# A change to a kernel

A Trainium2 kernel in raw Bass. Each change is traced through the code before it is run; then its result is given, and at the end why.

## The inputs

From the reference program:

~~~python
D_MODEL = 2048
BATCH = 1
SEQ = 256
DEPTH = 1
GRID_W = 64
WIN_H = 8
WIN_W = 16
Q_BLOCK = 128
HEAD_DIM = 128
NA_WIDTH = D_MODEL // 2
NA_HEADS = NA_WIDTH // HEAD_DIM
SSM_WIDTH = D_MODEL // 4
SSM_CH = 16
SSM_GROUPS = SSM_WIDTH // SSM_CH
SSM_STATE = 64
MEM_WIDTH = D_MODEL // 4
MEM_HEADS = 4
MEM_HEAD_DIM = MEM_WIDTH // MEM_HEADS
N_MEM = 256
MIX_WIDTH = NA_WIDTH + SSM_WIDTH + MEM_WIDTH
IN_WIDTH = 3 * NA_WIDTH + SSM_WIDTH + MEM_WIDTH
D_FF = 4 * D_MODEL
EPS = 1e-6
DT_MIN = 1e-3
DT_MAX = 1e-1
LAM_RE_MAX = -1e-4
_first_inputs = first_inputs
_narrow_inputs = first_inputs
HEAD_DIM_2 = 64
GROUP_HEADS = 8
GROUP_WIDTH = GROUP_HEADS * HEAD_DIM_2
N_GROUPS = 4
MIX_WIDTH_2 = N_GROUPS * GROUP_WIDTH
D_FF_2 = 4 * D_MODEL
NEG_INF = -1e30
BIG = 1e9
MLA_Q_RANK = 384
MLA_KV_RANK = 128
MLA_NOPE = 64
MLA_ROPE = 32
MLA_V = HEAD_DIM_2
ROPE_THETA = 10000.0
NSA_KV_HEADS = 2
NSA_KV_WIDTH = NSA_KV_HEADS * HEAD_DIM_2
NSA_CMP_LEN = 32
NSA_CMP_STRIDE = 16
NSA_TOP_N = 8
def setup_inputs(seed=0):
    out = dict(first_inputs(seed))
    for name, value in second_inputs(seed + 1).items():
        if name != "x":
            out[name + "_2"] = value
    return out
def setup_inputs(seed=0):
    import zlib
    import numpy as np
    out = dict(_drawn_inputs(seed))
    spreads = {}
    factors = {'ssm_lam_re': 64.0,
     'b_glu': 3.181,
     'mla_q_norm_2': 8.0,
     'mla_kv_norm_2': 3.906,
     'fox_b_f_2': 23.344,
     'nsa_cmp_pos_2': 3.379,
     'swa_sinks_2': 8.0,
     'ssm_b_re': 3.49,
     'ssm_b_im': 3.377,
     'ssm_c_re': 3.415,
     'ssm_c_im': 3.537}
    for name, (base, spread) in spreads.items():
        noise = np.random.default_rng([zlib.crc32(name.encode()), seed]).standard_normal(out[name].shape)
        drawn = base * np.exp(spread * noise) if base else spread * noise
        out[name] = __import__('jax').numpy.asarray(drawn.astype(out[name].dtype))
    for name, factor in factors.items():
        out[name] = (out[name] * factor).astype(out[name].dtype)
    return out
~~~

## The kernel

This version passes the check below. Parts that the changes do not touch are left out, as marked.

~~~python
import concourse.bass as bass
from concourse import mybir
from contextlib import ExitStack
import numpy as np
S = 256
P = 128
TT = S // P
D = 2048
KT = D // P
DFF = 4 * D
FT = DFF // P
EPS = 1e-6
NEG = -1e30
GRID_W, WIN_H, WIN_W = 64, 8, 16
RPB_W = 2 * WIN_W - 1
RPB_H = 2 * WIN_H - 1
NA_HEADS, NA_D = 8, 128
MEM_HEADS, MEM_D = 4, 128
GROUPS, CH, ST = 32, 16, 64
# ... lines 20 to 22 left out
HEADS, HD = 8, 64
# ... lines 24 to 30 left out
SPLIT = 2
SLOT = 2048
HALF = SLOT // 2
SK = SLOT // 512
GAINS = [("mix_pre", 16), ("mem", 16), ("out", 16), ("post", 16), ("mlp_pre", 16), ("mlp_post", 16),
         ("b_glu", 4), ("ssm_d", 4), ("attn2", 16), ("mla_q", 3), ("mla_kv", 1), ("group", 16),
         ("mlp2", 16), ("final", 16), ("b_f", 1), ("sinks", 8)]
GCOL = {}
for _n, _w in GAINS:
    GCOL[_n] = sum(w for n, w in GAINS if n in GCOL)
# ... lines 41 to 53 stand in the diff
SPLIT_OF = {}
for _n, _k, _s, _ in STREAM:
    for _j in range(_k if _s else 0):
        SPLIT_OF[SLOT0[_n] + _j] = SPLIT0[_n] + _j
# ... lines 58 to 98 left out
        self.eng, self.sem, self.book, self.n = eng, sem, book, 0
    def did(self, ins, *name):
        ins.then_inc(self.sem, 1)
        self.n += 1
        if name:
            self.book[name] = self.n
    def own(self):
        self.eng.wait_ge(self.sem, self.n)
def program(nc, A, out, seen, book):
# ... lines 108 to 112 left out
    with ctx:
        def sem(name):
            return ctx.enter_context(nc.semaphore(name))
        def place(name, a, cols, dt=f32):
# ... lines 117 to 120 left out
        wh_t, wl_t = over("w_high", 8192, SPLIT * SLOT), over("w_low", 12288, SPLIT * SLOT)
# ... lines 122 to 126 left out
        region = place("region", 32768, 18784)
        ident, ones, gains = place("ident", 51552, P), place("ones", 51680, S), place("gains", 51936, NG)
        rinv, st = place("rinv", 52120, 4 * S), place("small_stats", 53144, 40)
        ps = ctx.enter_context(nc.psum_tensor("ps", [P, 8, 512], f32))
        t5_dram = nc.dram_tensor("t5_table", (2 * HEADS, P, 2 * S), f32, kind="Internal")
        def tiles(t, a, n, w=S):
            return t[:, a:a + n * w].rearrange("p (t s) -> p t s", s=w)
        xres, xn, mix = tiles(xres_t, 0, KT), tiles(xn_t, 0, KT), tiles(mix_t, 0, KT)
        xh, xl, mixh = tiles(xh_t, 0, KT), tiles(xl_t, 0, KT), tiles(mixh_t, 0, KT)
        def R(a, n, w=S):
            return tiles(region, a, n, w)
        def gain(name, i=0):
            c = GCOL[name] + i
            return gains[:, c:c + 1]
# ... lines 141 to 149 left out
        decay, t1b, turns = mix[:, 0:4], mix[:, 4:8], mix[:, 12:16]
        decay_f = mix_t[:, 0:1024]
        na_bias = R(14592, 8, 512)
        na_mask = scratch[:, 7168:7680]
# ... lines 154 to 159 stand in the diff
        hot, t5mask, t5tab = (region[:, 17040 + 512 * i:17552 + 512 * i] for i in range(3))
        sq_, sk_ = R(6144, 4), region[:, 7168:7424]
        small0, kpe = region[:, 7424:7680], region[:, 7680:7936]
        nq, nk, nv = R(7936, 4), R(8960, 4), R(9984, 2, 384)
# ... lines 164 to 190 left out
        pe_done, act_done, dve_done, pool_done = sem("pe_done"), sem("act_done"), sem("dve_done"), sem("pool_done")
        slot_loaded = [sem(f"slot{i}_loaded") for i in range(RING)]
        rounded = sem("rounded")
# ... lines 194 to 200 stand in the diff
        ssm_loaded, na_loaded = sem("ssm_loaded"), sem("na_loaded")
        blk2_loaded, t5_in, t5_out, t5_loaded = sem("blk2_loaded"), sem("t5_in"), sem("t5_out"), sem("t5_loaded")
        out_written = sem("out_written")
        block = ctx.enter_context(nc.Block())
        def at(*name):
            return seen[name] if seen is not None else 1
        def accs(name, k=0):
            a = 2 * ((ACC0[name] + k) % 2)
# ... lines 209 to 214 stand in the diff
            return dict(qs=qs, ks=ks, bias=bias, scale=scale, v=v, mix_tile=mix_tile, base=base, hd=hd, probs=probs,
                        probTs=probTs, n=nkeys, sink=sink, gate=gate, extra=extra, first=first, last=last,
                        keys=[P * (t + 1) if causal_ else nkeys for t in range(TT)])
# ... lines 218 to 228 left out
        for h in range(HEADS):
            units.append(unit(sq_[grp(h), h % 4], sk_[grp(h), :], near_tiles(HEADS + h), HD ** -0.5,
                              lambda kt, h=h: nv[:, kt, 256 + 64 * (h // 4):320 + 64 * (h // 4)],
                              12 + h // 2, 64 * (h % 2), HD, prob2, probT2, sink=h))
        for h in range(HEADS):
            for b in range(3):
                if b == 0:
                    cb = near(h, slice(CMP_LEN - 1, S, CMP_STRIDE))
                    units.append(unit(nq[grp(h), h % 4], kcmp[grp(h), :], cb, HD ** -0.5,
                                      lambda kt, h=h: vcmp[:, 64 * (h // 4):64 * (h // 4) + 64],
                                      8 + h // 2, 64 * (h % 2), HD, prob2, probT2, nkeys=NCMP, gate=3 * h,
                                      first=True, last=False))
                else:
                    units.append(unit(nq[grp(h), h % 4], nk[grp(h), 1 + b], near_tiles(h), HD ** -0.5,
                                      lambda kt, h=h, b=b: nv[:, kt, 128 * (b - 1) + 64 * (h // 4):128 * (b - 1) + 64 * (h // 4) + 64],
                                      8 + h // 2, 64 * (h % 2), HD, prob2, probT2, gate=3 * h + b,
                                      first=False, last=b == 2))
        for h in range(HEADS):
            units.append(unit(fq[half(h), h // 2], fk[half(h), h // 2], causal_tiles, HD ** -0.5,
                              lambda kt, h=h: fv[:, kt, 64 * h:64 * h + 64],
# ... lines 249 to 276 left out
        def split_slot(t, k):
            return t[:, (k % SPLIT) * SLOT:(k % SPLIT + 1) * SLOT]
# ... lines 279 to 297 left out
            def rows(w, c0, width, kt0, n=SK):
                return w[kt0 * P:(kt0 + n) * P, c0:c0 + width].rearrange("(k p) c -> p k c", p=P)
# ... lines 300 to 353 left out
        GAINS_OF = {"mlp": "mlp_pre"}
        @block.tensor
        def _(pe):
# ... lines 357 to 372 left out
            def wide3(acc, wh, wl, xh_, xl_, first, done, cols=4):
                for c in range(cols):
                    o, h = acc[:, c], wh[:, P * c:P * c + P]
                    nc.tensor.matmul(o, h, xh_, start=(first and c % 2 == 0), stop=False, skip_group_check=True)
                    nc.tensor.matmul(o, h, xl_, start=False, stop=False, skip_group_check=True)
                    last = nc.tensor.matmul(o, wl[:, P * c:P * c + P], xh_, start=False, stop=done, skip_group_check=True)
                return last
# ... lines 380 to 390 left out
            def group(name, x, form="wide", width=512, between=()):
                acc_free(name)
                for j in range(KT // SK):
                    n, w = take()
                    w = w[:, 0:SK * width].rearrange("p (k c) -> p k c", k=SK)
                    for k in range(SK):
                        kt = SK * j + k
# ... lines 398 to 404 left out
            def group3(name, norm_name, h, l, form="wide", width=512, sk=SK):
                acc_free(name)
                cols = width // P
                for j in range(KT // sk):
                    k = SPLIT_OF[SLOT0[name] + j]
                    for c in range(sk // 4):
                        pe.wait_ge(dve_done, at(norm_name, "out", j * sk // 4 + c))
                    pe.wait_ge(split_ready, 2 * (k + 1))
                    wh, wl = (split_slot(t, k)[:, 0:sk * width].rearrange("p (k c) -> p k c", k=sk) for t in (wh_t, wl_t))
                    for q in range(sk):
                        kt = sk * j + q
                        a = (wh[:, q], wl[:, q], h[:, kt], l[:, kt], kt == 0, kt == KT - 1)
                        last = wide3(acc4(name), *a, cols=cols) if form == "wide" else tall3(accs(name), *a, n=width)
                    last.then_inc(split_used, 1)
                    state["n"] += 1
            def up(name, norm_name):
                k0, a0 = SPLIT0[name], ACC0[name]
# ... lines 422 to 436 stand in the diff
                with pe.Fori(1, FF1_ITERS) as i:
                    body(i)
# ... lines 439 to 445 stand in the diff
                        if norm_name is None:
                            kt = j
                            if j % 4 == 0:
                                pe.wait_ge(chunk_ready, i * 2 + (CHUNK0[name] + j // 4 + 1))
                        else:
# ... lines 451 to 460 stand in the diff
                        body(i, False)
                else:
# ... lines 463 to 480 stand in the diff
                    pe.wait_ge(dve_done, at("yev", i - 1))
                d, jt = i // 4, i % 4
                x = ut[:, jt] if d == 0 else ut[:, jt, ::-1]
# ... lines 484 to 498 left out
            def attention(which):
                lo, hi = RANGE[which]
                def score(i):
                    x = units[i]
                    n = x["n"]
                    if i - 2 >= lo:
                        pe.wait_ge(dve_done, at("scaled", i - 2))
                    o = scores_ps(i, n)
                    for t in range(TT):
# ... lines 508 to 511 left out
                        if ex is not None:
                            b = 64 * (ex % 2)
                            col = ident[b:b + 8, b + ex:b + ex + 1]
# ... lines 515 to 560 left out
            for part, src in enumerate((bt[2], bt[3])):
                src = src.rearrange("p t s -> p (t s)")
# ... lines 563 to 566 left out
            first = state["n"]
            due = {first + (7 * i) // 2: i for i in range(CHUNKS)}
            def ssm_steps(n):
                if n + 1 in due and due[n + 1]:
                    ssm_y(due[n + 1] - 1)
                if n in due:
                    if due[n] == 0:
                        pe.wait_ge(act_done, at("bbarT"))
                        pe.wait_ge(act_done, at("evac", "u"))
# ... lines 576 to 590 left out
            pe.wait_ge(act_done, at("evac", "qm"))
            pe.wait_ge(dve_done, at("yev", CHUNKS - 1))
            attention("1")
# ... lines 594 to 605 stand in the diff
                    pe.wait_ge(t5_in, 32)
                    m.did(nc.tensor.matmul(ps[0:2 * HEADS, 6, :], rinv[0:BUCKETS, S:S + 2 * HEADS], hot[0:BUCKETS, :],
                                           start=True, stop=True), "t5_table")
# ... lines 609 to 645 left out
            pe.wait_ge(act_done, at("evac", "small"))
# ... lines 647 to 657 left out
            pe.wait_ge(dve_done, at("mlan", "sumread"))
# ... lines 659 to 661 left out
            pe.wait_ge(act_done, at("gates"))
            pe.wait_ge(dve_done, at("ready2"))
            pe.wait_ge(act_done, at("evac", "mv"))
            attention("2")
# ... lines 666 to 674 stand in the diff
            def square(name, src, dst, parts=None, ready=None):
                for c in (range(src.shape[1] // 4) if parts is None else parts):
                    if ready is not None:
                        ready(c)
                    m.did(nc.scalar.activation(dst[:, 4 * c:4 * c + 4], src[:, 4 * c:4 * c + 4], ACT.Square), name, "sq", c)
            def high(name, h, x=mix):
# ... lines 681 to 695 stand in the diff
                if k >= SPLIT:
                    act.wait_ge(split_used, i * BODY + (k - SPLIT + 1))
                for h in range(2):
                    r = slice(cols // 2 * h, cols // 2 * (h + 1))
                    nc.scalar.activation(split_slot(wh_t, k)[:, r], ring_slot(n)[:, r], ACT.Copy).then_inc(rounded, 1)
            def root(name, groups):
                act.wait_ge(dve_done, at(name, "rec"))
                r = rinv[:, 0:groups * S]
                m.did(nc.scalar.activation(r, r, ACT.Sqrt), name, "rinv")
            def acc_done(name):
                last = SLOT0[name] + dict((n, k) for n, k, *_ in STREAM)[name] - 1
                if last in SPLIT_OF:
                    act.wait_ge(split_used, SPLIT_OF[last] + 1)
                else:
                    act.wait_ge(pe_done, at("acc", name))
            def evac(name, dst, src=None, bias=None):
                acc_done(name)
                src = acc4(name) if src is None else src
                nc.scalar.activation(dst, src, ACT.Copy).then_inc(acc_freed, 1)
                act.wait_ge(acc_freed, ACC0[name] + 1)
                m.own()
                m.did(nc.scalar.activation(st[:, 36:37], onec, ACT.Copy), "evac", name)
            def evac_hidden(name, g, i=0):
                act.wait_ge(split_used, i * BODY + (SPLIT0[name] + 4 * (g + 1)))
                act.wait_ge(small_loaded, 32)
                nc.scalar.activation(cut(hid_f, i, 1024 * g, 2048, 1024), accs(name, g).rearrange("p b c -> p (b c)"),
                                     ACT.Relu).then_inc(acc_freed, 1)
# ... lines 723 to 732 left out
                body(0, True)
                with act.Fori(1, FF1_ITERS) as i:
                    body(i)
# ... lines 736 to 765 stand in the diff
                    x = units[i]
                    n = x["n"]
                    act.wait_ge(dve_done, at("max", i))
# ... lines 769 to 776 left out
                def turned(i):
                    x = units[i]
                    act.wait_ge(pe_done, at("turned", i))
                    if i - 2 >= lo:
                        act.wait_ge(pe_done, at("value", i - 2))
                    w = min(P, x["n"])
                    kt, t0, c = turned_tiles(x)[-1]
                    c += S - P * t0
                    m.did(nc.scalar.activation(x["probTs"][0:w, i % 2, 0:c], ps[0:w, (6, 2)[i % 2], 0:c], ACT.Copy), "probT", i)
                def outs(i):
# ... lines 787 to 789 left out
                    act.wait_ge(pe_done, at("value", i))
# ... lines 791 to 858 left out
            for c in range(4):
# ... lines 860 to 862 left out
                else:
                    last.then_inc(acc_freed, 1)
            act.wait_ge(acc_freed, ACC0["glu"] + 1)
# ... lines 866 to 868 left out
            act.wait_ge(pe_done, at("y", CHUNKS - 1))
            act.dma_start(na_mask, A["na_mask"]).then_inc(na_loaded, 16)
            rpb = A["na_rpb"]
            for r in range(S // GRID_W):
                for rk in range(S // GRID_W):
                    src = bass.AP(rpb.tensor, (rk - r + WIN_H - 1) * RPB_W + WIN_W - 1, [[NA_HEADS * RPB_H * RPB_W - 1, GRID_W], [RPB_H * RPB_W, NA_HEADS], [1, GRID_W]])
                    c0 = S * (r // 2) + GRID_W * rk
                    act.dma_start(na_bias[64 * (r % 2):64 * (r % 2) + 64, :, c0:c0 + GRID_W], src).then_inc(na_loaded, 16)
# ... lines 877 to 879 left out
            act.wait_ge(pe_done, at("value", U1 - 1))
            square("outn", mix, xo)
            round_slot("wout1", 0)
            round_slot("wout1", 1)
            root("outn", 3)
# ... lines 885 to 903 stand in the diff
            act.dma_start(hot, A["t5"][:, 0:512]).then_inc(t5_in, 16)
            act.dma_start(rinv[0:BUCKETS, S:S + 2 * HEADS], A["rel"]).then_inc(t5_in, 16)
            act.dma_start(t5mask, A["t5"][:, 512:1024]).then_inc(blk2_loaded, 16)
            act.dma_start(region[:, 13824:14976], A["block2"]).then_inc(blk2_loaded, 16)
            act.dma_start(region[:, 16144:16400], A["cmp_w2"]).then_inc(blk2_loaded, 16)
            act.dma_start(region[:, 16976:17040], A["cmp_pos"]).then_inc(blk2_loaded, 16)
# ... lines 910 to 912 left out
            act.wait_ge(dve_done, at("attn2", "out", 3))
            evac("mla_c", mix[:, 0:4])
            act.wait_ge(dve_done, at("t5_masked"))
            act.dma_start(t5_dram.ap(), t5tab[0:2 * HEADS, :].unsqueeze(1).to_broadcast([2 * HEADS, P, 2 * S])).then_inc(t5_out, 16)
            act.wait_ge(t5_out, 16)
            src = bass.AP(t5_dram.ap().tensor, P - 1, [[2 * S - 1, P], [2 * S * P, 2 * HEADS], [1, 384]])
            act.dma_start(t5, src).then_inc(t5_loaded, 16)
# ... lines 920 to 961 left out
            act.wait_ge(pe_done, at("acc", "cmpv"))
# ... lines 963 to 967 left out
            act.wait_ge(pe_done, at("gates_turned"))
# ... lines 969 to 972 left out
            act.wait_ge(pe_done, at("value", len(units) - 1))
            square("group", mix, xo)
            round_slot("wout2", 0)
            round_slot("wout2", 1)
            root("group", 4)
# ... lines 978 to 989 stand in the diff
            m = Marks(pool, pool_done, book)
            MAGIC = 12582912.0
            pool.wait_ge(dve_done, at("frac"))
            pool.wait_ge(ssm_loaded, 64)
            pool.wait_ge(split_used, SPLIT0["memv"] + 4)
            pool.wait_ge(dve_done, at("bbar"))
            time = iota.unsqueeze(1).to_broadcast([P, 4, S])
            for i in range(CHUNKS):
                col = lambda k: ssm[k][:, 4 * i:4 * i + 4].unsqueeze(2).to_broadcast([P, 4, S])
                if i:
                    pool.wait_ge(act_done, at("tables", i - 1))
# ... lines 1001 to 1012 left out
        @block.vector
        def _(dve):
            m = Marks(dve, dve_done, book)
# ... lines 1016 to 1057 stand in the diff
                    dve.wait_ge(rounded, i * (2 * BODY) + (2 * k + h + 1))
                    r = slice(cols // 2 * h, cols // 2 * (h + 1))
                    V.tensor_tensor(split_slot(wl_t, k)[:, r], ring_slot(n)[:, r], split_slot(wh_t, k)[:, r].bitcast(f32),
                                    ALU.subtract).then_inc(split_ready, 1)
            def norm_split(name, src, full, h, l, groups, col=None):
                dve.wait_ge(act_done, at(name, "rinv"))
                m.own()
                def lows(c):
                    dve.wait_ge(act_done, at(name, "high", c))
                    r = slice(4 * c, 4 * c + 4)
                    tt(l[:, r], full[:, r], h[:, r].bitcast(f32), ALU.subtract, name, "out", c)
                for c in range(4):
                    for t in range(4 * c, 4 * c + 4):
                        g = [g for g, (a, n) in enumerate(groups) if a <= t < a + n][0]
                        m.did(V.scalar_tensor_tensor(full[:, t], src[:, t], gain(col or name, t), rinv[:, S * g:S * g + S],
                                                     ALU.mult, ALU.mult), name, "full", c)
                    if c:
# ... lines 1075 to 1089 stand in the diff
                        if j == 1 and not first:
                            squared(-1, i)
                        if j == 3 and first:
# ... lines 1093 to 1100 stand in the diff
                    body(i)
                return lambda: squared(1, FF1_ITERS - 1)
            def down(name, pending):
                def chunk(q, i=0):
                    r = slice(4 * (q % 2), 4 * (q % 2) + 4)
                    dve.wait_ge(chunk_rounded, i * 2 + (CHUNK0[name] + q + 1))
# ... lines 1107 to 1118 stand in the diff
                        if j % 4 == 0:
                            chunk(j // 4, i)
                        low(name, j, i)
            def scaled(name, src, dst, g, n, a=0, col=None):
                dve.wait_ge(act_done, at(name, "rinv"))
                m.own()
                for t in range(n):
                    m.did(V.scalar_tensor_tensor(dst[:, a + t], src[:, a + t], gain(col or name, a + t), rinv[:, S * g:S * g + S],
                                                 ALU.mult, ALU.mult), name, "out")
                    if t % 4 == 3:
                        book[name, "out", t // 4] = m.n
            def attention(which, between=()):
                lo, hi = RANGE[which]
                def scale(i):
                    x = units[i]
                    n, r = x["n"], i % 4
                    dve.wait_ge(pe_done, at("scores", i))
                    if i - 3 >= lo:
                        dve.wait_ge(pe_done, at("turned", i - 3))
                    if i - 4 >= lo:
                        dve.wait_ge(act_done, at("exp", i - 4))
# ... lines 1140 to 1142 left out
                    if x["bias"] is None:
                        ins = V.tensor_scalar(s, scores_ps(i, n), x["scale"], None, ALU.mult)
                    elif isinstance(x["bias"], list):
                        for t, w in enumerate(x["keys"]):
                            r_ = slice(n * t, n * t + w)
                            ins = V.scalar_tensor_tensor(s[:, r_], scores_ps(i, n)[:, r_], x["scale"], x["bias"][t], ALU.mult, ALU.add)
                            if t == 0:
                                m.did(ins)
                    elif len(x["bias"].shape) == 2:
                        ins = V.scalar_tensor_tensor(s, scores_ps(i, n), x["scale"], x["bias"], ALU.mult, ALU.add)
                    else:
                        ins = V.scalar_tensor_tensor(k3(s), k3(scores_ps(i, n)), x["scale"], x["bias"], ALU.mult, ALU.add)
# ... lines 1155 to 1323 left out
            dve.wait_ge(act_done, at("gelu_tanh"))
# ... lines 1325 to 1330 left out
            dve.wait_ge(act_done, at("glu_gate"))
# ... lines 1332 to 1342 left out
            low("wout1", 0)
            low("wout1", 1)
            moments("outn", [1024, 512, 512])
# ... lines 1346 to 1370 stand in the diff
            low("fq", 0)
            dve.wait_ge(blk2_loaded, 64)
            dve.wait_ge(pe_done, at("t5_table"))
# ... lines 1374 to 1381 left out
            for b in range(2):
                dve.wait_ge(act_done, at("evac", "nk"))
                src = nk[:, b]
                win = bass.AP(src.tensor, src.offset, [list(src.ap[0]), [1, CMP_LEN], [CMP_STRIDE, NCMP]])
                tt(kcp[b], win, cpos[:, b].unsqueeze(2).to_broadcast([P, CMP_LEN, NCMP]), ALU.add, "kcp", b)
            dve.wait_ge(act_done, at("small0"))
            m.did(V.scalar_tensor_tensor(fneg, small0, -1.0, small0, ALU.mult, ALU.max), "f_abs")
            for b, name in enumerate(("cmpk", "cmpv")):
                dve.wait_ge(act_done, at("evac", name))
# ... lines 1391 to 1422 left out
            dve.wait_ge(act_done, at("evac", "small"))
# ... lines 1424 to 1426 left out
            dve.wait_ge(act_done, at("evac", "kper"))
# ... lines 1428 to 1433 left out
            dve.wait_ge(act_done, at("gates"))
# ... lines 1435 to 1441 left out
            low("wout2", 0)
            low("wout2", 1)
            moments("group", [512] * 4)
# ... lines 1445 to 1459 stand in the diff
    f = np.float32
    fm = lambda x: np.ascontiguousarray(x.reshape(S, KT, P).transpose(2, 1, 0))
    cols = lambda v: v.reshape(-1, P).T
# ... lines 1463 to 1471 left out
    st = lambda x: x.reshape(2 * GROUPS // 2, P).T
# ... lines 1473 to 1481 left out
    rows = lambda x: np.ascontiguousarray(x.transpose(3, 4, 0, 1, 2, 5, 6).reshape(P, 64, 32))
# ... lines 1483 to 1524 left out
~~~

## The check

Each version is built for the chip and then run in the instruction-level simulator with its race detector on. The run must end, and the outputs must be finite and agree with the reference within bounds. A version can fail by a data race, a semaphore race, a deadlock, NaN or inf, wrong values, a read of memory that it has not written, or a refusal by the build. The simulator fills memory that was never written with NaN and refuses most reads of bytes that still belong to an earlier tile.

## Change 1, to the kernel above

~~~diff
--- before.py
+++ after.py
@@ -41,13 +41,13 @@
 NG = sum(w for _, w in GAINS)
 STREAM = [("memk", 4, True, 1), ("memv", 4, True, 1), ("u", 4, False, 1)]
 STREAM += [(g, 4, False, 1) for g in ("q0", "q1", "k0", "k1", "v0", "v1", "qm")]
-STREAM += [("glu", 1, False, 1), ("wout1", 16, True, 4), ("ff1_1", 64, True, 16), ("ff2_1", 64, True, 4)]
+STREAM += [("glu", 1, False, 1), ("wout1", 16, True, 0), ("ff1_1", 64, True, 16), ("ff2_1", 64, True, 0)]
 W2_GROUPS = ("mla_c", "fq", "fk", "fv", "nq", "nk", "nv", "sq")
 STREAM += [(g, 4, True, 1) for g in W2_GROUPS]
 STREAM += [("small", 2, True, 1), ("cmpk", 1, False, 1), ("cmpk2", 0, False, 1), ("cmpv", 1, False, 1), ("cmpv2", 0, False, 1),
            ("uqa", 1, False, 1), ("uqar", 0, False, 1), ("uqb", 1, False, 1), ("uqbr", 0, False, 1), ("kper", 0, False, 1),
            ("kna", 0, False, 1), ("knb", 0, False, 1), ("mv", 1, False, 1),
-           ("wout2", 16, True, 4), ("ff1_2", 64, True, 16), ("ff2_2", 64, True, 4)]
+           ("wout2", 16, True, 0), ("ff1_2", 64, True, 16), ("ff2_2", 64, True, 0)]
 SLOT0 = {n: sum(x[1] for x in STREAM[:i]) for i, (n, *_) in enumerate(STREAM)}
 SPLIT0 = {n: sum(x[1] for x in STREAM[:i] if x[2]) for i, (n, *_) in enumerate(STREAM)}
 ACC0 = {n: sum(x[3] for x in STREAM[:i]) for i, (n, *_) in enumerate(STREAM)}
@@ -154,6 +154,10 @@
         prob1, probT1 = tiles(scratch, 0, 3, 512), tiles(scratch, 2048, 2, 512)
         ssm = [rinv[:, S + 32 * i:S + 32 * i + 32] for i in range(24)]
         xo, hid_f = R(0, KT), region[:, 0:FT * S]
+        ytok, sq_out = R(0, TT, D), R(4096, 4, D // 2)
+        diag = rinv[:, S:2 * S].rearrange("p (t q) -> p t q", t=TT)
+        ssq, var, phi, phi2, ssq_a = (st[:, 2 * i:2 * i + 2] for i in range(5))
+        LEFT, RIGHT = slice(0, D // 2), slice(D // 2, D)
         spare = R(4096, KT)
         t5 = R(0, 2 * HEADS, 384)
         prob2, probT2 = prob1, probT1
@@ -194,7 +198,7 @@
         split_ready = sem("split_ready")
         split_used = sem("split_used")
         acc_freed = sem("acc_freed")
-        hidden_squared = sem("hidden_squared")
+        half_done = sem("half_done")
         hidden_ready = sem("hidden_ready")
         small_loaded = sem("small_loaded")
         mem_loaded, x_loaded = sem("mem_loaded"), sem("x_loaded")
@@ -209,6 +213,13 @@
             return ps[:, a:a + 2, :]
         def acc4(name, k=0):
             return accs(name, k).rearrange("p b (h s) -> p (b h) s", s=S)
+        DOWNS = ("wout1", "ff2_1", "wout2", "ff2_2")
+        SLOTS = {n: k for n, k, *_ in STREAM}
+        HALF_END = {n: sum(SLOTS[x] for x in DOWNS[:i + 1]) for i, n in enumerate(DOWNS)}
+        def rows_ps(t):
+            return ps[:, 4 * (1 - t):4 * (1 - t) + 4, :].rearrange("p b c -> p (b c)")
+        def cols_ps(kt):
+            return ps[:, 4 + kt // 2 % 4, S * (kt % 2):S * (kt % 2) + S]
         def unit(qs, ks, bias, scale, v, mix_tile, base, hd, probs, probTs, nkeys=S, sink=None, gate=None,
                  extra=None, first=True, last=True):
             causal_ = isinstance(bias, list)
@@ -422,15 +433,16 @@
                 def body(i, first=False):
                     for j in range(BODY):
                         if j == 4 and first:
-                            folded_norm(norm_name, spare)
+                            token_sum(norm_name, spare)
                         k, g = k0 + j, j // 4
                         if j % 4 == 0:
                             pe.wait_ge(acc_freed, i * 2 + (a0 + g - 1))
-                        pe.wait_ge(dve_done, at(GAINS_OF.get(norm_name, norm_name), "out", j % 4))
                         pe.wait_ge(split_ready, i * (2 * BODY) + 2 * (k + 1))
                         wh, wl = (split_slot(t, k).rearrange("p (k c) -> p k c", k=SK) for t in (wh_t, wl_t))
                         for q in range(SK):
                             kt = SK * (j % 4) + q
+                            if first and j < 4:
+                                pe.wait_ge(dve_done, at(GAINS_OF.get(norm_name, norm_name), "out", kt))
                             last = wide3(acc4(name, g), wh[:, q], wl[:, q], xh[:, kt], xl[:, kt], kt == 0, kt == KT - 1)
                         last.then_inc(split_used, 1)
                 body(0, True)
@@ -439,7 +451,6 @@
                 state["n"] += BODY * FF1_ITERS
             def down(name, iters, norm_name=None):
                 k0, a0 = SPLIT0[name], ACC0[name]
-                acc = ps[:, :, :].rearrange("p b (h s) -> p (b h) s", s=S)
                 def body(i, first):
                     for j in range(BODY):
                         k = k0 + j
@@ -451,10 +462,19 @@
                             kt = BODY * i + j
                             pe.wait_ge(dve_done, at(norm_name, "out", kt // 4))
                         pe.wait_ge(split_ready, i * (2 * BODY) + 2 * (k + 1))
-                        last = wide3(acc, split_slot(wh_t, k), split_slot(wl_t, k), xh[:, kt], xl[:, kt],
-                                     first and j == 0, True, cols=KT)
+                        wh, wl = split_slot(wh_t, k), split_slot(wl_t, k)
+                        for t in range(TT):
+                            if first and j == 0 and t == 1:
+                                pe.wait_ge(acc_freed, a0)
+                            h, l = (x[:, kt, P * t:P * t + P] for x in (xh, xl))
+                            for c in range(4):
+                                o, r = ps[:, 4 * (1 - t) + c, :], slice(512 * c, 512 * c + 512)
+                                nc.tensor.matmul(o, h, wh[:, r], start=(first and j == 0), stop=False, skip_group_check=True)
+                                nc.tensor.matmul(o, h, wl[:, r], start=False, stop=False, skip_group_check=True)
+                                last = nc.tensor.matmul(o, l, wh[:, r], start=False, stop=True, skip_group_check=True)
+                            if t == 0:
+                                last.then_inc(half_done, 1)
                         last.then_inc(split_used, 1)
-                pe.wait_ge(acc_freed, a0)
                 body(0, True)
                 if norm_name is None:
                     with pe.Fori(1, iters) as i:
@@ -463,18 +483,33 @@
                     for i in range(1, iters):
                         body(i, False)
                 state["n"] += BODY * iters
-            def norm(name, sq, groups):
+            def token_sum(name, sq):
+                pe.wait_ge(dve_done, at(name, "folded"))
+                for t in range(TT):
+                    for q in range(4):
+                        last = nc.tensor.matmul(ps[:, 4, t:t + 1], sq[:, q, P * t:P * t + P], ones[:, 0:1], start=(q == 0), stop=(q == 3))
+                m.did(last, name, "sum")
+            def columns(name, scaled_by=None):
+                pe.wait_ge(dve_done, at(name, "rows"))
+                pe.wait_ge(act_done, at(name, "rows"))
+                for kt in range(KT):
+                    if kt >= 8 and kt % 2 == 0:
+                        pe.wait_ge(dve_done, at(name, "added", kt - 7))
+                    o = cols_ps(kt)
+                    for t in range(TT):
+                        y = ytok[:, t, P * kt:P * kt + P]
+                        if scaled_by is None:
+                            last = nc.tensor.transpose(o[:, P * t:P * t + P], y, ident[:, :])
+                        else:
+                            last = nc.tensor.matmul(o[:, P * t:P * t + P], y, scaled_by[:, t], start=True, stop=True)
+                    m.did(last, name, "column", kt)
+            def norm(name, sq, groups, bank=4):
                 for g, (a, n) in enumerate(groups):
                     for t in range(n):
                         if (a + t) % 4 == 0:
                             pe.wait_ge(act_done, at(name, "sq", (a + t) // 4))
-                        last = nc.tensor.matmul(ps[:, 4 + g // 2, S * (g % 2):S * (g % 2) + S], ones[:, 0:P], sq[:, a + t],
+                        last = nc.tensor.matmul(ps[:, bank + g // 2, S * (g % 2):S * (g % 2) + S], ones[:, 0:P], sq[:, a + t],
                                                 start=(t == 0), stop=(t == n - 1))
-                m.did(last, name, "sum")
-            def folded_norm(name, sq):
-                pe.wait_ge(dve_done, at(name, "folded"))
-                for t in range(4):
-                    last = nc.tensor.matmul(ps[:, 4, 0:S], ones[:, 0:P], sq[:, t], start=(t == 0), stop=(t == 3))
                 m.did(last, name, "sum")
             def bu(i):
                 if i:
@@ -594,12 +629,11 @@
             norm("outn", xo, [(0, 8), (8, 4), (12, 4)])
             pe.wait_ge(dve_done, at("outn", "sumread"))
             down("wout1", WOUT_ITERS, "outn")
-            folded_norm("post", spare)
+            columns("post", diag)
             up("ff1_1", "mlp")
             down("ff2_1", FF2_ITERS)
-            folded_norm("mpost", spare)
-            pe.wait_ge(dve_done, at("mpost", "sumread"))
-            folded_norm("attn2", mix)
+            columns("mpost", diag)
+            norm("attn2", mix, [(0, KT)], 0)
             for g in W2_GROUPS:
                 group3(g, "attn2", xh, xl, "tall" if g in ("fv", "nv") else "wide", 384 if g == "nv" else 512)
                 if g == "mla_c":
@@ -666,9 +700,11 @@
             norm("group", xo, [(0, 4), (4, 4), (8, 4), (12, 4)])
             pe.wait_ge(dve_done, at("group", "sumread"))
             down("wout2", WOUT_ITERS, "group")
+            columns("post2")
             up("ff1_2", "mlp2")
             down("ff2_2", FF2_ITERS)
-            folded_norm("final", mix)
+            columns("mpost2")
+            norm("final", mix, [(0, KT)], 0)
         @block.scalar
         def _(act):
             m = Marks(act, act_done, book)
@@ -681,15 +717,31 @@
                 for c in range(4):
                     act.wait_ge(dve_done, at(name, "full", c))
                     m.did(nc.scalar.activation(h[:, 4 * c:4 * c + 4], x[:, 4 * c:4 * c + 4], ACT.Copy), name, "high", c)
-            def high_gained(name, ready):
+            def high_gained(name, product_name, after=None):
                 for t in range(KT):
-                    if t % 4 == 0:
-                        ready(t // 4)
-                    m.did(nc.scalar.activation(xh[:, t], xres[:, t], ACT.Copy, scale=gain(name, t)), name, "high", t // 4)
+                    act.wait_ge(dve_done, at(product_name, "added", t))
+                    m.did(nc.scalar.activation(xh[:, t], xres[:, t], ACT.Copy, scale=gain(name, t)), name, "high", t)
+                    if t == 3 and after is not None:
+                        round_slot(after, 1)
             def added(name):
-                return lambda c: act.wait_ge(dve_done, at(name, "added", c))
-            def summed(name):
-                return lambda c: act.wait_ge(acc_freed, ACC0[name] + c + 1)
+                return lambda c: act.wait_ge(dve_done, at(name, "added", 4 * c + 3))
+            def row_sums(name, product):
+                for t in range(TT):
+                    if t == 0:
+                        act.wait_ge(half_done, HALF_END[product])
+                    else:
+                        act.wait_ge(split_used, SPLIT0[product] + SLOTS[product])
+                    m.did(nc.scalar.activation(sq_out[:, 2 + t], rows_ps(t)[:, RIGHT], ACT.Square, accum_out=ssq_a[:, t:t + 1]), name, "ssq")
+                    m.did(nc.scalar.activation(ytok[:, t, RIGHT], rows_ps(t)[:, RIGHT], ACT.Copy), name, "rows")
+                act.wait_ge(dve_done, at(name, "rec"))
+                m.did(nc.scalar.activation(var, var, ACT.Sqrt), name, "rinv")
+            def half_rows(name, product, scale=None):
+                if scale is not None:
+                    act.wait_ge(half_done, HALF_END[product])
+                    m.did(nc.scalar.activation(ytok[:, 0], rows_ps(0), ACT.Copy, scale=scale[:, 0:1]))
+                act.wait_ge(split_used, SPLIT0[product] + SLOTS[product])
+                m.did(nc.scalar.activation(ytok[:, 1, RIGHT], rows_ps(1)[:, RIGHT], ACT.Copy,
+                                           scale=1.0 if scale is None else scale[:, 1:2]), name, "rows")
             def round_slot(name, j, i=0, cols=SLOT):
                 n, k = SLOT0[name] + j, SPLIT0[name] + j
                 act.wait_ge(slot_loaded[n % RING], i * (16 * BODY // RING) + 16 * (n // RING + 1))
@@ -736,30 +788,25 @@
             def chunk(name, q, i=0):
                 c = CHUNK0[name] + q
                 act.wait_ge(hidden_ready, i * 2 + (c + 1))
-                if q >= 2 or not isinstance(i, int):
+                if isinstance(i, int):
+                    act.wait_ge(split_used, SPLIT0[name] - 4 + q + 1)
+                else:
                     act.wait_ge(split_used, i * BODY + (SPLIT0[name] + 4 * (q - 1)))
                 act.wait_ge(small_loaded, 32)
                 nc.scalar.activation(xh[:, 4 * (q % 2):4 * (q % 2) + 4].rearrange("p t s -> p (t s)"),
                                      cut(hid_f, i, 1024 * q, 2048, 1024), ACT.Copy).then_inc(chunk_rounded, 1)
             def down(name, iters, pending=None):
+                chunk(name, 0)
                 round_slot(name, 0)
                 pending()
-                chunk(name, 0)
+                chunk(name, 1)
                 for j in range(1, BODY):
-                    if j == 4:
-                        chunk(name, 1)
                     round_slot(name, j)
                 with act.Fori(1, iters) as i:
                     for j in range(BODY):
                         if j % 4 == 0:
                             chunk(name, j // 4, i)
                         round_slot(name, j, i)
-            def evac_all(name):
-                act.wait_ge(split_used, SPLIT0[name] + dict((n, k) for n, k, *_ in STREAM)[name])
-                for e in range(4):
-                    nc.scalar.activation(region[:, 1024 * e:1024 * e + 1024], ps[:, 2 * e:2 * e + 2, :].rearrange("p b c -> p (b c)"),
-                                         ACT.Copy).then_inc(acc_freed, 1)
-                act.wait_ge(acc_freed, ACC0[name] + 4)
             def attention(which):
                 lo, hi = RANGE[which]
                 def exps(i):
@@ -885,19 +932,14 @@
             high("outn", xh)
             for j in range(2, 2 * BODY):
                 round_slot("wout1", j)
-            evac_all("wout1")
-            square("post", xo, spare, (2, 3))
             round_slot("ff1_1", 0)
-            round_slot("ff1_1", 1)
-            root("post", 1)
-            high_gained("mlp_pre", added("post"))
+            row_sums("post", "wout1")
+            high_gained("mlp_pre", "post", "ff1_1")
             up("ff1_1", "mlp")
             down("ff2_1", FF2_ITERS, lambda: evac_hidden("ff1_1", 1, FF1_ITERS - 1))
-            evac_all("ff2_1")
-            square("mpost", xo, spare, (2, 3))
             round_slot("mla_c", 0)
+            row_sums("mpost", "ff2_1")
             round_slot("mla_c", 1)
-            root("mpost", 1)
             square("attn2", xres, mix, ready=added("mpost"))
             root("attn2", 1)
             high("attn2", xh)
@@ -978,12 +1020,13 @@
             high("group", xh)
             for j in range(2, 2 * BODY):
                 round_slot("wout2", j)
-            high_gained("mlp2", summed("wout2"))
             round_slot("ff1_2", 0)
-            round_slot("ff1_2", 1)
+            half_rows("post2", "wout2")
+            high_gained("mlp2", "post2", "ff1_2")
             up("ff1_2", "mlp2")
             down("ff2_2", FF2_ITERS, lambda: evac_hidden("ff1_2", 1, FF1_ITERS - 1))
-            square("final", xres, mix, ready=summed("ff2_2"))
+            half_rows("mpost2", "ff2_2", phi)
+            square("final", xres, mix, ready=added("mpost2"))
             root("final", 1)
         @block.gpsimd
         def _(pool):
@@ -1016,42 +1059,92 @@
             V = nc.vector
             def tt(o, a, b, op, *name):
                 m.did(V.tensor_tensor(o, a, b, op), *name)
-            def fold(name, sq, product=None):
-                for c in range(2 if product is not None else 0):
-                    dve.wait_ge(acc_freed, ACC0[product] + c + 1)
-                    r = slice(4 * c, 4 * c + 4)
-                    tt(sq[:, r], xo[:, r], xo[:, r], ALU.mult)
+            def fold(name, sq):
                 for c in range(1, 4):
-                    if product is None or c > 1:
-                        dve.wait_ge(act_done, at(name, "sq", c))
+                    dve.wait_ge(act_done, at(name, "sq", c))
                     m.own()
                     tt(sq[:, 0:4], sq[:, 0:4], sq[:, 4 * c:4 * c + 4], ALU.add, name, "folded")
-            def moments(name, dims, at_col=0):
+            def token_factor(name):
                 dve.wait_ge(pe_done, at(name, "sum"))
+                m.did(V.tensor_scalar(var, ps[:, 4, 0:TT], 1.0 / D, EPS, ALU.mult, ALU.add))
+                m.own()
+                m.did(V.reciprocal(phi, var))
+                m.own()
+                tt(phi2, phi, phi, ALU.mult, name, "factor")
+            def row_sums(name, product):
+                for t in range(TT):
+                    if t == 0:
+                        dve.wait_ge(half_done, HALF_END[product])
+                    else:
+                        dve.wait_ge(split_used, SPLIT0[product] + SLOTS[product])
+                    y = ytok[:, t, LEFT]
+                    m.did(V.tensor_copy(y, rows_ps(t)[:, LEFT]))
+                    m.own()
+                    m.did(V.scalar_tensor_tensor(sq_out[:, t], y, 1.0, y, ALU.mult, ALU.mult, accum_out=ssq[:, t:t + 1]))
+                m.own()
+            def rows(name, product, scale=None):
+                if scale is None:
+                    dve.wait_ge(half_done, HALF_END[product])
+                    m.did(V.tensor_copy(ytok[:, 0], rows_ps(0)))
+                dve.wait_ge(split_used, SPLIT0[product] + SLOTS[product])
+                if scale is None:
+                    ins = V.tensor_copy(ytok[:, 1, LEFT], rows_ps(1)[:, LEFT])
+                else:
+                    ins = V.tensor_scalar(ytok[:, 1, LEFT], rows_ps(1)[:, LEFT], scale[:, 1:2], None, ALU.mult)
+                m.did(ins, name, "rows")
+            def row_factors(name, scale=None, scale2=None):
+                dve.wait_ge(act_done, at(name, "ssq"))
+                tt(ssq, ssq, ssq_a, ALU.add)
+                m.own()
+                if scale is not None:
+                    tt(ssq, ssq, scale2, ALU.mult)
+                    m.own()
+                m.did(V.tensor_scalar(var, ssq, 1.0 / D, EPS, ALU.mult, ALU.add))
+                m.own()
+                m.did(V.reciprocal(var, var), name, "rec")
+                dve.wait_ge(act_done, at(name, "rinv"))
+                if scale is not None:
+                    tt(var, var, scale, ALU.mult)
+                    m.own()
+                for t in range(TT):
+                    m.did(V.tensor_scalar(diag[:, t], ident[:, :], var[:, t:t + 1], None, ALU.mult), name, "rows")
+            def residual_gained(name, col, then=None):
+                for kt in range(KT):
+                    dve.wait_ge(pe_done, at(name, "column", kt | 1))
+                    m.did(V.scalar_tensor_tensor(xres[:, kt], cols_ps(kt), gain(col, kt), xres[:, kt], ALU.mult, ALU.add), name, "added", kt)
+                    if then is not None and kt:
+                        then(kt - 1)
+                if then is not None:
+                    then(KT - 1)
+            def residual(name, then=None):
+                for kt in range(0, KT, 2):
+                    dve.wait_ge(pe_done, at(name, "column", kt + 1))
+                    r = slice(kt, kt + 2)
+                    src = ps[:, 4 + kt // 2 % 4, :].rearrange("p (t s) -> p t s", s=S)
+                    tt(xres[:, r], xres[:, r], src, ALU.add, name, "added", kt)
+                    book[name, "added", kt + 1] = m.n
+                    if then is not None and kt:
+                        then(kt - 2)
+                        then(kt - 1)
+                if then is not None:
+                    then(KT - 2)
+                    then(KT - 1)
+            def moments(name, dims, bank=4):
+                dve.wait_ge(pe_done, at(name, "sum"))
                 m.own()
                 for g, d in enumerate(dims):
-                    last = V.tensor_scalar(rinv[:, at_col + S * g:at_col + S * g + S], ps[:, 4 + g // 2, S * (g % 2):S * (g % 2) + S],
+                    last = V.tensor_scalar(rinv[:, S * g:S * g + S], ps[:, bank + g // 2, S * (g % 2):S * (g % 2) + S],
                                            1.0 / d, EPS, ALU.mult, ALU.add)
                     m.did(last, name, "sumread")
                 m.own()
-                r = rinv[:, at_col:at_col + len(dims) * S]
+                r = rinv[:, 0:len(dims) * S]
                 m.did(V.reciprocal(r, r), name, "rec")
-            def low_gained(name, c):
-                dve.wait_ge(act_done, at(name, "high", c))
-                for t in range(4 * c, 4 * c + 4):
-                    m.did(V.scalar_tensor_tensor(xl[:, t], xres[:, t], gain(name, t), xh[:, t].bitcast(f32),
-                                                 ALU.mult, ALU.subtract), name, "out", c)
-            def add_product(name, then=None):
-                n = dict((n, k) for n, k, *_ in STREAM)[name]
-                dve.wait_ge(split_used, SPLIT0[name] + n)
-                for c in range(4):
-                    r = slice(4 * c, 4 * c + 4)
-                    src = ps[:, 2 * c:2 * c + 2, :].rearrange("p b (h s) -> p (b h) s", s=S)
-                    V.tensor_tensor(xres[:, r], xres[:, r], src, ALU.add).then_inc(acc_freed, 1)
-                    if then is not None:
-                        dve.wait_ge(acc_freed, ACC0[name] + c + 1)
-                        then(c)
-                dve.wait_ge(acc_freed, ACC0[name] + 4)
+            def low_gained(name, t, after=None):
+                dve.wait_ge(act_done, at(name, "high", t))
+                m.did(V.scalar_tensor_tensor(xl[:, t], xres[:, t], gain(name, t), xh[:, t].bitcast(f32),
+                                             ALU.mult, ALU.subtract), name, "out", t)
+                if t == 7 and after is not None:
+                    low(after, 1)
             def low(name, j, i=0, cols=SLOT):
                 n, k = SLOT0[name] + j, SPLIT0[name] + j
                 for h in range(2):
@@ -1075,15 +1168,10 @@
                         lows(c - 1)
                 lows(3)
             def up(name, norm_name):
-                factor = rinv[:, S:2 * S].unsqueeze(1).to_broadcast([P, 4, S])
-                g0 = 0 if name == "ff1_1" else DFF // 512
                 def squared(g, i):
                     h = cut(hid_f, i, 1024 * g, 2048, 1024)
-                    h4 = h.rearrange("p (t s) -> p t s", s=S)
                     dve.wait_ge(acc_freed, i * 2 + (ACC0[name] + g + 1))
-                    V.tensor_tensor(h, h, h, ALU.mult).then_inc(hidden_squared, 1)
-                    dve.wait_ge(hidden_squared, i * 2 + (g0 + g + 1))
-                    V.tensor_tensor(h4, h4, factor, ALU.mult).then_inc(hidden_ready, 1)
+                    V.tensor_tensor(h, h, h, ALU.mult).then_inc(hidden_ready, 1)
                 def body(i, first=False):
                     for j in range(2 if first else 0, BODY):
                         low(name, j, i)
@@ -1093,8 +1181,7 @@
                             fold(norm_name, spare)
                         if j == 5:
                             if first:
-                                moments(norm_name, [D], S)
-                                m.own()
+                                token_factor(norm_name)
                             squared(0, i)
                 body(0, True)
                 with dve.Fori(1, FF1_ITERS) as i:
@@ -1107,12 +1194,11 @@
                     fl = lambda a: a.rearrange("p t s -> p (t s)")
                     V.tensor_tensor(fl(xl[:, r]), cut(hid_f, i, 1024 * q, 2048, 1024), fl(xh[:, r]).bitcast(f32),
                                     ALU.subtract).then_inc(chunk_ready, 1)
+                chunk(0)
                 low(name, 0)
                 pending()
-                chunk(0)
+                chunk(1)
                 for j in range(1, BODY):
-                    if j == 4:
-                        chunk(1)
                     low(name, j)
                 with dve.Fori(1, FF2_ITERS) as i:
                     for j in range(BODY):
@@ -1346,25 +1432,17 @@
             norm_split("outn", mix, mix, xh, xl, [(0, 8), (8, 4), (12, 4)], "out")
             for j in range(2, 2 * BODY):
                 low("wout1", j)
-            def post(name, product, col, first, then=None):
-                fold(name, spare, product)
-                low(first, 0)
-                low(first, 1)
-                moments(name, [D])
-                for c in range(4):
-                    scaled(name, xo, xo, 0, 4, 4 * c, col)
-                    m.own()
-                    r = slice(4 * c, 4 * c + 4)
-                    tt(xres[:, r], xres[:, r], xo[:, r], ALU.add, name, "added", c)
-                    if then is not None and c:
-                        then(c - 1)
-                if then is not None:
-                    then(3)
-            post("post", "wout1", "post", "ff1_1", lambda c: low_gained("mlp_pre", c))
+            low("ff1_1", 0)
+            row_sums("post", "wout1")
+            row_factors("post")
+            residual_gained("post", "post", lambda t: low_gained("mlp_pre", t, "ff1_1"))
             down("ff2_1", up("ff1_1", "mlp"))
-            post("mpost", "ff2_1", "mlp_post", "mla_c")
-            fold("attn2", mix)
-            moments("attn2", [D])
+            low("mla_c", 0)
+            row_sums("mpost", "ff2_1")
+            row_factors("mpost", phi, phi2)
+            residual_gained("mpost", "mlp_post")
+            low("mla_c", 1)
+            moments("attn2", [D], 0)
             norm_split("attn2", xres, mix, xh, xl, [(0, KT)])
             low("mla_c", 2)
             low("mla_c", 3)
@@ -1445,15 +1523,13 @@
             norm_split("group", mix, mix, xh, xl, [(0, 4), (4, 4), (8, 4), (12, 4)])
             for j in range(2, 2 * BODY):
                 low("wout2", j)
-            add_product("wout2")
-            for c in range(4):
-                low_gained("mlp2", c)
             low("ff1_2", 0)
-            low("ff1_2", 1)
+            rows("post2", "wout2")
+            residual("post2", lambda t: low_gained("mlp2", t, "ff1_2"))
             down("ff2_2", up("ff1_2", "mlp2"))
-            add_product("ff2_2")
-            fold("final", mix)
-            moments("final", [D])
+            rows("mpost2", "ff2_2", phi)
+            residual("mpost2")
+            moments("final", [D], 0)
             scaled("final", xres, xn, 0, KT)
 def pack(inputs):
     a = {k: np.asarray(v) for k, v in inputs.items()}
~~~

### Trace

1. Hunks in order.
- STREAM: the fourth field of wout1, ff2_1, wout2, ff2_2 goes from 4 to 0, so `ACC0` of later groups falls.
- Views: `ytok` (region 0..4095), `sq_out` (region 4096..8191), `diag` (rinv S..2S), and five two-column statistics in `st` 0..9.
- `hidden_squared` goes, `half_done` comes. `rows_ps(t)`: t=0 banks 4-7, t=1 banks 0-3. `cols_ps(kt)`: banks 4-7.
- PE: `up` waits per kt, `down` makes token rows, `token_sum`, `columns`, and `norm` with a bank.
- ACT: `row_sums`, `half_rows`, per-tile `high_gained`, `chunk` order; `evac_all` goes.
- DVE: `row_sums`, `rows`, `row_factors`, `residual`, `residual_gained`, `token_factor`; `post` and `add_product` go.

2. `acc_freed` counts. Removed: four increments per product, from `evac_all` or `add_product`. The fields are now 0, matching. ff1 still gives two evacuations per trip; with 64 slots and eight per body that is 16. PE in `up` waits for `a0 - 1` at g=0, which no longer covers the product's readers. Are banks 0-3 still being read? `columns` stands before `up` on PE and is meant to wait for both readers, so its waits carry that duty; see step 6.

3. `down`. At j=0, t=0 overwrites banks 4-7 before any `acc_freed` wait. For wout1, PE has waited for `at("outn", "sumread")`, and the `norm` before it waits on ACT squares issued after the last attention unit. For ff2_1, bank 4 was read by `token_factor`; DVE makes the later `chunk_ready` afterwards in program order. t=1 waits `acc_freed` >= a0, covering banks 0-3. Each bank gets `start=True` once, on the first high product, and the two others add. A row of 512 fp32 fills exactly one bank, so the zero region in the Trainium skill's PSUM page clears nobody else's bits. This closes.

4. `half_done`. One increment per slot, after the t=0 matmuls: 16 for wout1, 64 for ff2_1, giving `HALF_END` 16, 80, 96, 160. Trip 0 contributes 8 and each loop trip 8 more. At the last slot the t=0 matmuls precede the increment, and matmuls complete in program order (TensorE page). The readers of banks 4-7 may then start while PE writes banks 0-3. ACT takes RIGHT (banks 6-7) and DVE takes LEFT (banks 4-5), so no bank is shared.

5. xh reuse in `chunk`. For ff2, chunk q=0 writes xh 0..3 after `split_used >= SPLIT0 - 3`. The last reader is slot `SPLIT0 - 4`, whose completion brings that count. q=1 needs `SPLIT0 - 2`, slot `SPLIT0 - 3` with kt 4..7. DVE follows ACT's `chunk_rounded`, and the order chunk 0, slot 0, pending, chunk 1 is the same on both engines. This closes.

6. `columns` opens with
`pe.wait_ge(dve_done, at(name, "rows"))`
`pe.wait_ge(act_done, at(name, "rows"))`.
Can one name serve two semaphores? `at(*name)` returns `seen[name]`; nothing in the key names an engine. `did` stores `self.book[name] = self.n`. ACT is built with `Marks(act, act_done, book)` and DVE with `Marks(dve, dve_done, book)`: the same `book`. DVE itself writes `book[name, "out", t // 4] = m.n`, so the dictionary is flat.

7. Who writes `("post", "rows")`? ACT in `row_sums`: `m.did(nc.scalar.activation(ytok[:, t, RIGHT], ...), name, "rows")`. DVE in `row_factors`: `m.did(V.tensor_scalar(diag[:, t], ...), name, "rows")`. The vector block is written after the scalar block, so the stored number is DVE's. Both PE waits therefore use DVE's count. The other names, "ssq", "column", "factor" and "added", each have one engine. Only "rows" is doubled, for post and mpost here, and for post2 and mpost2 through `half_rows` and DVE `rows`.

8. What does the ACT wait do with DVE's number? After its rows, ACT can make one more mark, `"rinv"`. It then enters `high_gained`, whose first line waits for `at("post", "added", 0)`. That mark comes from `residual_gained`, which waits for `at("post", "column", 1)` from PE, which is made after these two waits. So `act_done` can reach only A+1, A being ACT's count at its rows mark. If DVE's number N exceeds A+1, PE, ACT and DVE wait in a ring.

9. Which is larger? The full totals cannot be formed, since much of attention and the SSM is left out. Visible parts: for outn, DVE marks 3 `sumread`, 1 `rec`, 16 `full` and 4 `out`, 24 in all; ACT marks 4 squares, 1 `rinv` and 4 highs, 9 in all. Any other norm through `norm_split` adds 20 on DVE besides its moments. In post itself DVE marks 4 in `row_sums`, then the add, the affine, the reciprocal and two diagonals, 9 in all; ACT marks 4 by its last rows mark. Attention puts scaling, maximum and further work on DVE, against exponent, probT and output on ACT. ACT's evacuations add about one per group. The balance points strongly to N > A+1.

10. The other case: if N were smaller at post, the wait would be weak but harmless, because DVE's diagonal mark follows its wait for ACT's `"rinv"`, made after ACT's rows. At post2 nothing does that: DVE `rows` never waits for ACT. Column 8 reads `ytok[:, 1, RIGHT]`, and its extra wait for `added` 1 precedes every wait of DVE on ACT's highs. That would be a race. So a smaller number does not rescue the version.

11. Remaining places. `cols_ps` at kt=8 reuses bank 4 after `added` 1, kt=14 reuses bank 7 after `added` 7, and DVE reads a bank only after the odd column. `token_sum` writes bank 4 after `folded`, which DVE reaches after the residual. `diag` lies over the third operand area of rinv whose last reader, outn, is past. `norm` for attn2 in bank 0 follows `columns`, whose DVE wait covers the DVE reads of banks 0-3. ACT's reads of those banks precede its `"rinv"`, which DVE waited for. These close.

12. Weighing. The shared key "rows" is certain from the printed lines. Its first use is `columns("post", diag)`. With DVE's count ahead of ACT's, PE waits for ACT marks that ACT can make only after PE's columns, and no earlier fault was found. A race at post2 is the alternative if the counts fell the other way. The forecast is a deadlock at the first `columns`.

Verdict before the run: it deadlocks (chance of passing: 5 in 100).

### Result

The version deadlocked.

~~~text
DeadlockException: Deadlock detected!
simulate(): machine quiescent with 56 timeline(s) still parked — deadlock:
  core 0 I-10387: parked on SemWait { wait: SyncWait { sync_type: semaphore, id: 100, ant_name: Some("pe_done"), wait_mode: sem_ge_imm, wait_value: Some(99), wait_reg: None }, receive_overhead_ns: 7 }
  core 0 I-12230: parked on SemWait { wait: SyncWait { sync_type: semaphore, id: 96, ant_name: Some("barrier_Pool_Activation_PE_DVE_SP_gather"), wait_mode: sem_ge_imm, wait_value: Some(4), wait_reg: None }, receive_overhead_ns: 8 }
  core 0 I-197: parked on SemWait { wait: SyncWait { sync_type: semaphore, id: 109, ant_name: Some("split_ready"), wait_mode: sem_ge_imm, wait_value: Some(52), wait_reg: None }, receive_overhead_ns: 0 }
[cut]
~~~

## Trying a fix

Steps 6 to 9 found it: `"rows"` serves two semaphores. The `pe_done` 99 wait is likely DVE's for `column` 1; `split_ready` 52 is 2·(25+1), `ff1_1` slot 1. PE's own wait is cut. ACT's marks need their own key, in `half_rows` too.

~~~diff
--- before.py
+++ after.py
@@ -492,5 +492,5 @@
             def columns(name, scaled_by=None):
                 pe.wait_ge(dve_done, at(name, "rows"))
-                pe.wait_ge(act_done, at(name, "rows"))
+                pe.wait_ge(act_done, at(name, "act_rows"))
                 for kt in range(KT):
                     if kt >= 8 and kt % 2 == 0:
@@ -733,5 +733,5 @@
                         act.wait_ge(split_used, SPLIT0[product] + SLOTS[product])
                     m.did(nc.scalar.activation(sq_out[:, 2 + t], rows_ps(t)[:, RIGHT], ACT.Square, accum_out=ssq_a[:, t:t + 1]), name, "ssq")
-                    m.did(nc.scalar.activation(ytok[:, t, RIGHT], rows_ps(t)[:, RIGHT], ACT.Copy), name, "rows")
+                    m.did(nc.scalar.activation(ytok[:, t, RIGHT], rows_ps(t)[:, RIGHT], ACT.Copy), name, "act_rows")
                 act.wait_ge(dve_done, at(name, "rec"))
                 m.did(nc.scalar.activation(var, var, ACT.Sqrt), name, "rinv")
@@ -742,5 +742,5 @@
                 act.wait_ge(split_used, SPLIT0[product] + SLOTS[product])
                 m.did(nc.scalar.activation(ytok[:, 1, RIGHT], rows_ps(1)[:, RIGHT], ACT.Copy,
-                                           scale=1.0 if scale is None else scale[:, 1:2]), name, "rows")
+                                           scale=1.0 if scale is None else scale[:, 1:2]), name, "act_rows")
             def round_slot(name, j, i=0, cols=SLOT):
                 n, k = SLOT0[name] + j, SPLIT0[name] + j
~~~

Each PE wait now takes its own engine's count. ACT reaches its mark from `half_done` and `split_used` alone, and DVE's diagonals need only ACT's `"rinv"`, so `columns` can start. No semaphore count or memory address changes. All four products get the cure. The remaining risk is a fault the ring hid, such as the accumulated row sums or left-out uses of `st`; the printed order of banks and tiles holds, so passing is likely. Chance of passing: 85 in 100.

The patched version passed the check.

The run confirms that `columns` gets through once ACT's marks have their own key, `"act_rows"`; the patched version was not run on a chip. The patch cures the fault and gives up no overlap. The hang stands at post, though PE's own wait is cut from the message. In the printed lines only PE waits on `split_ready`, but PE at slot 1 of `ff1_1` would already have made every column, so DVE could not still be held at column 1; that the `split_ready` line belongs to another engine is inferred and rests on left-out lines. What the shared key would do at the later products is not shown; `half_rows` needs its hunk because `columns` now looks up `"act_rows"` there too. The forecast's "need only" is false: DVE's diagonals also wait for ACT's `"ssq"`, through `at(name, "ssq")`, and for `half_done` and `split_used`.

## Why change 1 failed

The rule comes from the code: one `book` serves all engines, a later mark under the same name replaces the earlier, and `at` looks up a name without its engine. Before the change PE's `folded_norm` waited for `"folded"`, which DVE alone files, so no such clash arose there. A chip would hang as well: the semaphore value cannot be reached.

The trace in hindsight. Steps 6 to 8 decided it. Step 9 chose deadlock over race by estimate: DVE's and ACT's full totals rest on left-out lines, and the deadlock now settles that DVE's number was out of ACT's reach. Step 11 is false in "third operand area of rinv": `diag` is `rinv[:, S:2 * S]`, the second S-wide piece. Step 4's split of banks 4-7 into LEFT and RIGHT holds for `row_sums` alone: at post2 DVE copies all of `rows_ps(0)`, and at mpost2 ACT does; its conclusion that no bank is shared still holds. Recounted and sound: `HALF_END` 16, 80, 96, 160; outn 24 against 9 marks; post 9 against 4. The patched version does not have step 10's conditional race, since PE waits for ACT's own rows mark; no run with the smaller count is shown.

To carry over. Where semaphore targets are looked up by name in a table shared by several engines, check for each wait that the entry it looks up was filed last by the engine whose semaphore it uses.
